# A change to a kernel

A Trainium2 kernel in Tile. Each change is traced through the code before it is run; then its result is given, and at the end why.

## The inputs

From the reference program:

~~~python
D_MODEL = 2048
BATCH = 1
SEQ = 512
DEPTH = 1
DEC_BATCH = 8
DEC_SEQ = 4
PAST_LEN = 4096
PAGE_SIZE = 128
MIX_WIDTH = D_MODEL
ATTN_WIDTH = MIX_WIDTH // 2
POOL_WIDTH = MIX_WIDTH - ATTN_WIDTH
HEAD_DIM = 64
N_HEADS_A = ATTN_WIDTH // HEAD_DIM
DILATED_CONFIGS = ((128, 1), (512, 4), (2048, 16))
MAX_WINDOW = max(w for w, _ in DILATED_CONFIGS)
BLOCK = 128
POOL_WINDOWS = (2, 4, 8, 16)
N_POOL_GROUPS = len(POOL_WINDOWS)
POOL_GROUP_DIM = POOL_WIDTH // N_POOL_GROUPS
POOL_STATE = max(POOL_WINDOWS) - 1
NUM_BUCKETS = 32
MAX_DISTANCE = MAX_WINDOW
D_FF = -(-8 * D_MODEL // (3 * 256)) * 256
IN_COLS = 3 * ATTN_WIDTH + POOL_WIDTH
EPS = 1e-6
kernel_name = "hymba_dilated_pool_decoder_step"
_drawn_inputs = setup_inputs
def setup_inputs(seed: int = 0) -> dict:
    key = jax.random.key(seed)
    ks = jax.random.split(key, 16)
    win_cache = min(MAX_WINDOW, PAST_LEN)
    nrm = jax.random.normal
    f32 = jnp.float32
    return {
        "x_prompt": nrm(ks[0], (BATCH, SEQ, D_MODEL), f32),
        "x_sample": nrm(ks[1], (DEC_BATCH, DEC_SEQ, D_MODEL), f32),
        "cache_k": nrm(ks[2], (DEPTH, DEC_BATCH, win_cache, N_HEADS_A, HEAD_DIM), f32),
        "cache_v": nrm(ks[3], (DEPTH, DEC_BATCH, win_cache, N_HEADS_A, HEAD_DIM), f32),
        "state_pool": nrm(ks[4], (DEPTH, DEC_BATCH, POOL_STATE, POOL_WIDTH), f32),
        "rel_bias": 0.5 * nrm(ks[5], (NUM_BUCKETS, N_HEADS_A), f32),
        "norm_mix": 1.0 + 0.05 * nrm(ks[6], (DEPTH, D_MODEL), f32),
        "w_in": nrm(ks[7], (DEPTH, D_MODEL, IN_COLS), f32) * D_MODEL ** -0.5,
        "w_pool": nrm(ks[8], (DEPTH, N_POOL_GROUPS, POOL_GROUP_DIM, POOL_GROUP_DIM), f32) * POOL_GROUP_DIM ** -0.5,
        "pool_scale": 1.0 + 0.05 * nrm(ks[9], (DEPTH, POOL_WIDTH), f32),
        "w_out": nrm(ks[10], (DEPTH, MIX_WIDTH, D_MODEL), f32) * MIX_WIDTH ** -0.5,
        "norm_ffn": 1.0 + 0.05 * nrm(ks[11], (DEPTH, D_MODEL), f32),
        "w_gate": nrm(ks[12], (DEPTH, D_MODEL, D_FF), f32) * D_MODEL ** -0.5,
        "w_up": nrm(ks[13], (DEPTH, D_MODEL, D_FF), f32) * D_MODEL ** -0.5,
        "w_down": nrm(ks[14], (DEPTH, D_FF, D_MODEL), f32) * D_FF ** -0.5,
        "norm_final": 1.0 + 0.05 * nrm(ks[15], (D_MODEL,), f32),
    }
def setup_inputs(seed=0):
    import zlib
    import numpy as np
    out = dict(_drawn_inputs(seed))
    spreads = {}
    factors = {}
    for name, (base, spread) in spreads.items():
        noise = np.random.default_rng([zlib.crc32(name.encode()), seed]).standard_normal(out[name].shape)
        drawn = base * np.exp(spread * noise) if base else spread * noise
        out[name] = __import__('jax').numpy.asarray(drawn.astype(out[name].dtype))
    for name, factor in factors.items():
        out[name] = (out[name] * factor).astype(out[name].dtype)
    return out
~~~

## The kernel

This version passes the check below. Parts that the changes do not touch are left out, as marked.

~~~python
import math
from collections import deque
from contextlib import ExitStack
import numpy as np
import concourse.bass as bass
import concourse.tile as tile
from concourse import mybir
F32 = mybir.dt.float32
F32R = mybir.dt.float32r
AF = mybir.ActivationFunctionType
ALU = mybir.AluOpType
AX = mybir.AxisListType
PSUM = bass.MemoryType.PSUM
DRAM = bass.MemoryType.DRAM
P = 128
DM = 2048
KT = DM // P
SEQ = 512
DB, DT = 8, 4
NS = DB * DT
TOK = SEQ + NS
HALF = TOK // 2
H, DH = 16, 64
FF = 5632
NFF = FF // P
NB = 32
WC = 2048
EPS = 1e-6
NEG = -1.0e30
CONFIGS = ((128, 1), (512, 4), (2048, 16))
POOL_W = (2, 4, 8, 16)
PST = 15
KEYS = [i for i in range(WC - 512) if i % 16 < DT] + list(range(WC - 512, WC))
NK = len(KEYS)
NJ = NK // P
NL = NK + NS
HL = NL // 2
# ... lines 38 to 45 stand in the diff
    v = np.log(np.float32(d) / np.float32(NB // 2)) / np.float32(math.log(WC / (NB // 2))) * np.float32(NB // 2)
    return min(NB // 2 + int(v), NB - 1)
def mult(d):
    return sum(1 for w, s in CONFIGS if 0 <= d <= w and d % s == 0)
def split12(x):
    m, e = np.frexp(np.float64(x))
    hi = np.ldexp(np.round(m * 4096) / 4096, e)
    return np.float32(hi), np.float32(np.float64(x) - hi)
def constants():
    c = {}
    c33 = np.zeros((NB + 1, 640), np.float32)
    for x in range(640):
        d = 511 - x
        n = mult(d)
        if n:
            c33[bucket(d), x] = 1.0
            c33[NB, x] = math.log(n)
        else:
            c33[NB, x] = NEG
    c["c33"] = c33
    boh = np.zeros((P, NL), np.float32)
    brow = np.zeros((16, NL), np.float32)
    for k in range(NL):
        for t in range(DT):
            d = WC + t - KEYS[k] if k < NK else t - (k - NK) % DT
            n = mult(d)
# ... lines 72 to 81 left out
    r = np.arange(P)
    rh, rb, rl, rt = r // 64, r // 8 % 8, r // 4 % 2, r % 4
    sel = np.zeros((16, P), np.float32)
# ... lines 85 to 89 left out
    c["delta"] = (r[:, None] // NB == np.arange(DT)[None]).astype(np.float32)
    vm = (rb[:, None, None] % 4 == np.arange(4)[None, :, None]) & (rl[:, None, None] == np.arange(P)[None, None] // 64)
    c["vmask"] = vm.astype(np.float32)
    c["sel64"] = ((rh * 32 + rb * 4 + rt)[:, None] == np.arange(64)[None]).astype(np.float32)
    c["rcnt"] = np.ascontiguousarray(np.broadcast_to(1.0 / np.arange(1, 17, dtype=np.float32), (P, 16)))
    c["ident"] = np.eye(P, dtype=np.float32)
    return c
class Stream:
    def __init__(self, nc, pool, units, width, ahead_dma, ahead_prep, held):
        self.nc, self.pool, self.units, self.width = nc, pool, units, width
        self.ahead_dma, self.ahead_prep, self.held = ahead_dma, ahead_prep, held
        self.nd = self.nh = self.np = self.nu = 0
        self.lead = 1
        self.raw, self.parts = {}, {}
    def load(self, upto):
        while self.nd < min(len(self.units), upto):
            ap = self.units[self.nd]
            t = self.pool.tile([P, self.width, P], F32, tag="raw", name="raw", bufs=self.ahead_dma)
            self.nc.sync.dma_start(t[:, :ap.shape[1]], ap)
            self.raw[self.nd] = (t, ap.shape[1])
            self.nd += 1
    def prep(self, upto):
        nc = self.nc
        bufs = self.ahead_prep + self.held + 1
        upto = min(len(self.units), upto)
        while self.np < upto:
            while self.nh < min(len(self.units), self.np + 1 + self.lead):
                self.load(self.nh + 1)
                t, n = self.raw.pop(self.nh)
                hi = self.pool.tile([P, self.width, P], F32R, tag="whi", name="whi", bufs=bufs)
                nc.scalar.activation(hi[:, :n], t[:, :n], AF.Copy)
                self.parts[self.nh] = (t, hi, n)
                self.nh += 1
            t, hi, n = self.parts[self.np]
            lo = self.pool.tile([P, self.width, P], F32R, tag="wlo", name="wlo", bufs=bufs - 1)
            nc.vector.tensor_sub(lo[:, :n], t[:, :n], hi[:, :n].bitcast(F32))
            self.parts[self.np] = (hi, lo, n)
            self.np += 1
    def next(self):
        self.prep(self.nu + 1 + self.ahead_prep)
        self.load(self.np + self.ahead_dma)
        return self.take()
    def take(self):
        r = self.parts.pop(self.nu)
        self.nu += 1
        return r
def program(ctx, tc, a):
    nc = tc.nc
    ctx.enter_context(tc.manual_schedule())
    def pool(name, side="left", **k):
        return tc.tile_pool(name=name, bufs=1, side=side, **k)
    cst = ctx.enter_context(pool("cst"))
    dr = ctx.enter_context(tc.tile_pool(name="dr", bufs=1, space=DRAM))
    pacc = ctx.enter_context(tc.tile_pool(name="pacc", bufs=1, space=PSUM))
    dma = nc.sync.dma_start
# ... lines 145 to 150 left out
    fd = dr.tile([H, 640], F32, name="fd")
    mixd = [dr.tile([P, TOK], F32, name=f"mixd{i}") for i in range(KT)]
    x1d = [dr.tile([P, TOK], F32, name=f"x1d{i}") for i in range(KT)]
    def two(t):
        return t.rearrange("p (a b) -> p a b", a=2)
    def acc_tile():
        return pacc.tile([P, 2, 512], F32, tag="acc", name="acc", bufs=2)
    def mm3(acc, wh, wl, xh, xl, i, kt, start, stop):
        for h in range(2):
            c = slice(h * HALF, (h + 1) * HALF)
            o = acc[:, h, :HALF]
            nc.tensor.matmul(o, wh[:, i, :], xh[:, kt, c], start=start, stop=False)
            nc.tensor.matmul(o, wh[:, i, :], xl[:, kt, c], start=False, stop=False)
            nc.tensor.matmul(o, wl[:, i, :], xh[:, kt, c], start=False, stop=stop)
    eps = cst.tile([P, 1], F32, name="eps")
    nc.gpsimd.memset(eps, EPS)
    first = cst.tile([P, 1], F32, name="first")
    nc.scalar.activation(first, eps, AF.Copy)
    def inv_rms_steps(pool, ssum, banks, out=None):
# ... lines 170 to 173 left out
        for k, c in enumerate(cols):
# ... lines 175 to 181 left out
        nc.vector.scalar_tensor_tensor(s, s, -0.5, v, op0=ALU.mult, op1=ALU.mult)
        nc.vector.scalar_tensor_tensor(r, s, 1.5, r, op0=ALU.add, op1=ALU.mult)
        yield
        yield
        for k, c in enumerate(cols):
            f = k * P
            w = min(P, n - f)
            o = banks[1][:, f:f + w] if f + w <= 512 else banks[0][:, :w]
            nc.tensor.matmul(o, r[:, k:k + 1].to_broadcast([P, P]), ident[:, f - c:f - c + w], start=True, stop=True)
        yield
        if out is not None:
            nc.vector.tensor_copy(out[:, :512], banks[1])
            nc.vector.tensor_copy(out[:, 512:], banks[0][:, :n - 512])
    def inv_rms(*args):
        for _ in inv_rms_steps(*args):
            pass
    UW = 4
    NU = KT // UW
    u_order = U_ORDER
    order = []
    for hp in range(8):
        order += [hp, 8 + hp, 16 + hp]
    order += [24 + ft for ft in u_order]
    col = lambda w, nt, u: w[nt][:, UW * u:UW * u + UW, :]
    units = []
    for u in range(NU):
        units += [col(a["w_in"], nt, u) for nt in order[:2]]
    for nt in order[2:]:
        units += [col(a["w_in"], nt, u) for u in range(NU)]
# ... lines 211 to 217 stand in the diff
    hp_ = pa.enter_context(pool("hp"))
    hH = hp_.tile([P, KT, TOK], F32R, name="hH")
    hL = hp_.tile([P, KT, TOK], F32R, name="hL")
    rinv = hp_.tile([P, TOK], F32, name="rinv")
    ep = pa.enter_context(pool("ep"))
    psx = ExitStack()
    pS = psx.enter_context(tc.tile_pool(name="pS", bufs=1, space=PSUM))
    qT, kT, vT, spl = {}, {}, {}, {}
    def q_out(hp, acc):
        qT[hp] = ep.tile([P, TOK], F32, name="qT", tag="tA")
        nc.vector.scalar_tensor_tensor(two(qT[hp]), acc[:, :, :HALF], DH ** -0.5, two(rinv), op0=ALU.mult, op1=ALU.mult)
    def k_out(hp, acc):
        kT[hp] = ep.tile([P, TOK], F32, name="kT", tag="tB")
        nc.vector.tensor_mul(two(kT[hp]), acc[:, :, :HALF], two(rinv))
        dma(a["k"][hp], kT[hp])
    def project(acc):
        for u in range(NU):
            wh, wl, _ = ws.next()
            for i in range(UW):
                kt = UW * u + i
                mm3(acc, wh, wl, hH, hL, i, kt, kt == 0, kt == KT - 1)
                yield
    accq, acck = acc_tile(), acc_tile()
    with pool("st", side="right") as sp:
        rb33 = sp.tile([NB + 1, H], F32, name="rb33")
# ... lines 243 to 246 left out
        f_sb = ep.tile([H, 640], F32, name="f_sb", tag="pm")
        ssum = sp.tile([P, TOK], F32, name="ssum")
        xts = [None] * KT
        def load_x(lo, hi):
            for kt in range(lo, hi):
                xts[kt] = sp.tile([P, TOK], F32, name="xt", tag="xt", bufs=KT)
                dma(xts[kt], a["xT"][kt])
        def norm_step(kt):
            x = xts[kt]
            gcol = gains[:, 0, kt:kt + 1]
            nc.scalar.activation(hH[:, kt, :], x, AF.Copy, scale=gcol)
            nc.vector.scalar_tensor_tensor(hL[:, kt, :], x, gcol, hH[:, kt, :].bitcast(F32), op0=ALU.mult,
                                           op1=ALU.subtract)
        def square_step(kt):
            if kt == 0:
                nc.scalar.activation(ssum, xts[kt], AF.Square)
            else:
                sq = sp.tile([P, TOK], F32, name="sq", tag="sq", bufs=2)
                nc.scalar.activation(sq, xts[kt], AF.Square)
                nc.vector.tensor_add(ssum, ssum, sq)
        load_x(0, 1)
        ws.load(2)
        load_x(1, 4)
        ws.load(4)
        load_x(4, 8)
        ws.lead = 0
        norm_step(0)
        ws.prep(2)
        norm_step(1)
        ws.load(6)
        load_x(8, 12)
        for u in range(NU):
            wq, wk = ws.take(), ws.take()
            for i in range(UW):
                kt = UW * u + i
# ... lines 282 to 285 left out
                if i >= 2:
                    ws.prep(2 * u + 1 + i)
                    ws.load(2 * u + 5 + i)
                if kt == 3:
                    load_x(12, KT)
                for acc, w in ((accq, wq), (acck, wk)):
                    mm3(acc, w[0], w[1], hH, hL, i, kt, kt == 0, kt == KT - 1)
# ... lines 293 to 300 left out
        ws.lead = 1
# ... lines 302 to 305 left out
        for i, _ in enumerate(project(accv)):
# ... lines 307 to 315 left out
    at = ra.enter_context(pool("at", side="right"))
# ... lines 317 to 366 left out
        for _ in range(4):
# ... lines 368 to 562 left out
        for _ in range(3):
# ... lines 564 to 626 left out
    def pool_weights(g):
        raw = wpp[g]
# ... lines 629 to 635 left out
        for _ in range(2):
# ... lines 637 to 651 left out
    def run(gen, n=10 ** 6):
        r = 0
        for _ in range(n):
            r = next(gen, -1)
            if r == -1:
                return -1
        return r or 0
# ... lines 659 to 668 left out
    def tick(lo, hi):
# ... lines 670 to 679 left out
        while samples and clock["s"] < (d - S_FROM) * S_STEPS / (S_TO - S_FROM):
            r = run(samples[0], 1)
            if r < 0:
                samples.popleft()
            elif r == 0:
                break
            clock["s"] += 1
    for hp in range(8):
        for out in (q_out, k_out, v_out):
            acc = accv
            if hp:
                acc = acc_tile()
                for _ in project(acc):
                    tick(SPAN * hp, SPAN * hp + SPAN - 2)
            if hp or out is v_out:
                out(hp, acc)
# ... lines 696 to 698 left out
        prompt.append(prompt_steps(hp))
        if hp % 2:
            samples.append(sample_steps(hp // 2))
    pool_load(u_order[0] // 2)
    state_load(u_order[0])
    dma(psc, a["pool_scale"])
    dma(rcnt, a["rcnt"])
    def to_dram(kt, m):
        dma(mixd[kt], m)
    def mix_in(kt, t):
        nc.scalar.activation(mH[:, kt], t, AF.Copy)
        nc.vector.tensor_sub(mL[:, kt], t, mH[:, kt].bitcast(F32))
    staged = deque()
    def mix_load():
        if mixes:
            kt = mixes.popleft()
            t = mx.tile([P, TOK], F32, name="mst", tag="mt", bufs=5)
            dma(t, mixd[kt])
            staged.append((kt, t))
    pb = ExitStack()
    ctx_b = ctx.enter_context(ExitStack())
    mixes = deque()
    pools = deque()
    pp = [pS, 1]
    for n, ft in enumerate(u_order):
        if n == 6:
            finish(prompt)
            while samples:
                run(samples.popleft())
            ra.close()
            psx.close()
            mx = ctx_b.enter_context(pool("mx", side="right"))
            mp = pb.enter_context(pool("mp", side="right"))
            mH = mp.tile([P, KT, TOK], F32R, name="mH")
            mL = mp.tile([P, KT, TOK], F32R, name="mL")
            pp[:] = [pb.enter_context(tc.tile_pool(name="pw", bufs=1, space=PSUM)), 2]
            mixes.extend(list(range(8)) + [8 + f for f in u_order[:4]])
            for _ in range(4):
                mix_load()
        acc = acc_tile()
        for i, _ in enumerate(project(acc)):
            tick(8 * SPAN, 8 * SPAN + 3 * KT)
            if pools and run(pools[0], 1) < 0:
                pools.popleft()
            if staged and i % 2 and (n > 6 or i > 5):
                mix_in(*staged.popleft())
                mix_load()
        if n % 2 == 0:
            pool_weights(ft // 2)
        elif n < 7:
            pool_load(u_order[n + 1] // 2)
        pools.append(u_out(ft, acc))
        run(pools[0], 1)
        if n % 2:
            pools.append(pool_out(ft // 2, pp, to_dram if n < 4 else mix_in))
    m_order = list(range(8)) + [8 + f for f in u_order]
    HK = KT // 2
    B11, B21, T2, T1, T3, T4 = range(6)
    bH = bL = None
    HF = NFF // 2
# ... lines 759 to 767 stand in the diff
            self.seq = [x for n, x in enumerate(seq) if x[0] < len(pairs) and x not in seq[:n]]
            self.np = self.nh = self.nl = 0
            self.q, self.s, self.parts, self.bank, self.cp = {}, {}, {}, {}, {}
            self.later = deque()
        def load(self, upto):
# ... lines 773 to 801 stand in the diff
                nc.vector.tensor_sub(lo, x, hi.bitcast(F32))
# ... lines 803 to 814 stand in the diff
                    x = r("a11")
                elif p == self.P2:
# ... lines 817 to 826 stand in the diff
                    x = self.q.pop((i, "s1", u))
                elif p == self.P7:
                    x = self.q.pop((i, "s3", u))
                elif p == self.P4:
                    x = self.q.pop((i, "a22", u))
                else:
                    x = new("s4")
                    nc.vector.tensor_add(x, self.q.pop((i, "a12", u)), self.s.pop((i, u)))
                hi = wpa.tile([P, UW, P], F32R, tag="whi", name="whi", bufs=5)
                nc.scalar.activation(hi, x, AF.Copy)
                self.parts[self.nh] = (x, hi)
# ... lines 838 to 872 stand in the diff
    def ff_out(wn, i, p, o):
        if p == wn.P1:
            cur[i] = (fp if i % 4 == 0 else mx).tile([P, 2, TOK], F32, name="gu", tag="h" if i % 2 == 0 else "t")
        r = cur[i]
        c = lambda x, y: r[:, x, y * HALF:(y + 1) * HALF]
        if p in (wn.P1, wn.P6, wn.P7):
            t = fp.tile([P, HALF], F32, name="cp", tag=f"cp{p}")
            nc.scalar.activation(t, o, AF.Copy)
            wn.cp[i, p] = t
        if p == wn.P2:
            nc.vector.tensor_add(c(0, 0), o, wn.cp.pop((i, wn.P1)))
        elif p == wn.P7:
            nc.vector.scalar_tensor_tensor(c(1, 1), wn.bank[i, "Z"][:, :HALF], -1.0, wn.cp.pop((i, wn.P7)),
                                           op0=ALU.mult, op1=ALU.subtract)
        elif p == wn.P4:
            nc.scalar.activation(c(1, 0), o, AF.Copy, scale=-1.0)
        elif p == wn.P3:
            nc.vector.tensor_add(c(0, 1), o, wn.cp.pop((i, wn.P6)))
            for n in range(2):
                wn.later.append(lambda n=n: nc.vector.tensor_mul(r[:, n], r[:, n], rinv2))
            if i % 2 == 0:
                wn.later.append(lambda: nc.scalar.activation(r, r, AF.Silu))
            else:
                g = cur.pop(i - 1)
                del cur[i]
                for n in range(2):
                    wn.later.append(lambda n=n: nc.vector.tensor_mul(g[:, n], g[:, n], r[:, n]))
                wn.later.append(lambda: dma(gd[i // 2], g))
    xs = {}
    nts = [nt for i in range(HK) for nt in (i, i + HK)]
    def load_x2(n):
        if n < KT:
            xs[n] = mx.tile([P, TOK], F32, name="xr", tag="mt", bufs=5)
            dma(xs[n], a["xT"][nts[n]])
    later = deque()
    def flush(n=10 ** 6):
# ... lines 909 to 915 stand in the diff
        acc = acc_tile()
        for u in range(NU):
            wh, wl, _ = ws.next()
            flush(3)
            if n == KT - 1 and u == 0:
                for w in ("a11", "a12"):
                    wn.load_unit(0, w, 0)
                    wn.load_unit(0, w, 1)
            if n == KT - 1 and u == NU - 1:
                wn.prep(2)
            for i in range(UW):
                j = UW * u + i
                if pools and run(pools[0], 1) < 0:
                    pools.popleft()
                mm3(acc, wh, wl, mH, mL, i, m_order[j], j == 0, j == KT - 1)
        if bH is None:
            assert not pools
            pa.close()
            bp = ctx_b.enter_context(pool("bp"))
            bH = [bp.tile([P, HK, HALF], F32R, name=f"bH{i}", tag=f"bH{i}") for i in range(6)]
            bL = [bp.tile([P, HK, HALF], F32R, name=f"bL{i}", tag=f"bL{i}") for i in range(6)]
            rinv2 = bp.tile([P, TOK], F32, name="rinv2")
            ssum2 = bp.tile([P, TOK], F32, name="ssum2")
        if n == KT - 1:
            wn.prep(3)
        x1 = mx.tile([P, TOK], F32, name="x1", tag="mt", bufs=5)
        nc.vector.tensor_add(two(x1), acc[:, :, :HALF], two(xs.pop(n)))
        dma(x1d[nt], x1)
        if n % 2 == 0:
            h = mx.tile([P, 2, TOK], F32, name="h", tag="h")
        later.append(lambda n=n, nt=nt, h=h, x1=x1:
                     nc.scalar.activation(h[:, n % 2], x1, AF.Copy, scale=gains[:, 1, nt:nt + 1]))
        def square(n=n, x1=x1):
            if n == 0:
                nc.scalar.activation(ssum2, x1, AF.Square)
            else:
                sq = mx.tile([P, TOK], F32, name="sq2", tag="mt", bufs=5)
                nc.scalar.activation(sq, x1, AF.Square)
                later.append(lambda: nc.vector.tensor_add(ssum2, ssum2, sq))
        later.append(square)
        if n % 2:
            t = mx.tile([P, 4, HALF], F32, name="t", tag="t")
            q = lambda i, j, h=h: h[:, i, j * HALF:(j + 1) * HALF]
            subs = [(q(0, 0), 1.0, q(0, 1)), (q(1, 1), -1.0, t[:, 0]), (q(1, 1), 1.0, q(0, 1)), (q(1, 0), -1.0, t[:, 1])]
            xs6 = [q(0, 0), q(1, 0), t[:, 1], t[:, 0], t[:, 2], t[:, 3]]
            k = n // 2
            high = lambda b, k=k, x=xs6: nc.scalar.activation(bH[b][:, k], x[b], AF.Copy)
            low = lambda b, k=k, x=xs6: nc.vector.tensor_sub(bL[b][:, k], x[b], bH[b][:, k].bitcast(F32))
            sub = lambda i, s=subs, t=t: nc.vector.scalar_tensor_tensor(t[:, i], *s[i], op0=ALU.mult, op1=ALU.subtract)
            todo = [(high, B11), (high, B21), (sub, 0), (sub, 1), (low, B11), (low, B21), (high, T2), (high, T1),
                    (low, T2), (low, T1), (sub, 2), (sub, 3), (high, T3), (high, T4), (low, T3), (low, T4)]
            later.extend([lambda f=f, x=x: f(x) for f, x in todo])
    flush(8)
    wn.prep(4)
# ... lines 970 to 976 stand in the diff
    for w in ("a11", "a12"):
        for u in range(2):
            wn.load_unit(1, w, u)
    wn.load(1)
    b22H = fp.tile([P, HK, HALF], F32R, name="b22H")
    b22L = fp.tile([P, HK, HALF], F32R, name="b22L")
    for p, n in ((wn.P1, B11), (wn.P2, B21), (wn.P6, T2), (wn.P5, T1), (wn.P7, T3), (wn.P4, T4)):
        ops[p] = (bH[n], bL[n])
    ops[wn.P3] = (b22H, b22L)
    b22 = {}
    rms = deque()
    def between(n):
        if n in (1, 2):
            flush(5)
        if n == 3:
            racc = acc_tile()
            rms.append(inv_rms_steps(fp, ssum2, (racc[:, 0], racc[:, 1]), rinv2))
        if rms and run(rms[0], 1) < 0:
            rms.popleft()
        if 1 <= n < 5:
            for k in (2 * n - 2, 2 * n - 1):
                b22[k] = mx.tile([P, HALF], F32, name="b22", tag="mt", bufs=5)
                dma(b22[k], x1d[HK + k][:, HALF:])
        if 3 <= n < 7:
            for k in (2 * n - 6, 2 * n - 5):
                gcol = gains[:, 1, HK + k:HK + k + 1]
# ... lines 1003 to 1015 stand in the diff
            return lambda: nc.vector.tensor_sub(gL[:, f], t, gH[:, f].bitcast(F32))
# ... lines 1017 to 1023 stand in the diff
            dma(t, gd[ff % HF][:, ff // HF])
            staged.append((f % UW, t, groups[-1]))
            if low:
                low()
                low = None
            if len(staged) > 2:
                low = split()
            yield
        while low or staged:
            if low:
# ... lines 1034 to 1102 stand in the diff
        nc.vector.tensor_mul(o, o, rinv3[:, None, :].to_broadcast([P, n, HALF]))
        dma(a["y"][nt:nt + n, :, h * HALF:(h + 1) * HALF].rearrange("n p c -> p n c"), o)
    for h in range(2):
        c = slice(h * HALF, (h + 1) * HALF)
        for nt in range(KT):
            if h == 0:
                last_load(nt + 3)
                last_high(nt + 2)
                last_low(nt + 1)
            o = acc4()[:, 0, :HALF]
            wh, wl = lastw[nt // 4]
            for i in range(UW):
                j = nt % 4 * UW + i
                nc.tensor.matmul(o, wh[:, j], gH[:, i, c], start=(i == 0), stop=False)
                nc.tensor.matmul(o, wh[:, j], gL[:, i, c], start=False, stop=False)
                nc.tensor.matmul(o, wl[:, j], gH[:, i, c], start=False, stop=(i == UW - 1))
            x = x2[:, nt, c]
            nc.vector.tensor_add(x, o, x)
            if squares:
                nc.vector.tensor_add(*squares.popleft())
# ... lines 1123 to 1129 stand in the diff
            if todo and nt > 1:
                todo.popleft()()
        racc = acc_tile()
        rms = inv_rms_steps(fq, ssum3[:, c], (racc[:, 0], racc[:, 1]))
        todo.extend([lambda r=rms: next(r, None)] * 4)
        todo.extend([lambda r=racc[:, 1, :HALF], h=h, nt=nt: scaled(r, h, nt, 2) for nt in range(0, KT, 2)])
    nc.vector.tensor_add(*squares.popleft())
    while todo:
        todo.popleft()()
def kernel(**inputs):
    import concourse.bacc as bacc
    from concourse.bass_utils import run_bass_kernel_spmd
    i = {k: np.asarray(v) for k, v in inputs.items()}
    con = np.ascontiguousarray
    def tiles(w):
        k, n = w.shape
        return con(w.reshape(k // P, P, n // P, P).transpose(2, 1, 0, 3))
    x = np.concatenate([i["x_prompt"][0], i["x_sample"].reshape(NS, DM)], 0)
    ins = constants()
    ins["xT"] = con(x.T.reshape(KT, P, TOK))
    ins["w_in"] = tiles(i["w_in"][0])
    wo = i["w_out"][0].reshape(KT, P, DM)
    ins["w_out"] = tiles(wo[list(range(8)) + [8 + f for f in U_ORDER]].reshape(DM, DM))
    ins["w_gate"] = tiles(i["w_gate"][0])
    ins["w_up"] = tiles(i["w_up"][0])
    ins["w_down"] = tiles(i["w_down"][0].reshape(NFF, P, DM)[F_ORDER].reshape(FF, DM))
    ins["w_pool"] = con(i["w_pool"][0].reshape(4, 2, P, 256).transpose(2, 0, 1, 3))
    ins["pool_scale"] = con(i["pool_scale"][0].reshape(8, P).T)
    g = np.stack([i["norm_mix"][0], i["norm_ffn"][0], i["norm_final"]])
# ... lines 1159 to 1163 left out
    ins["ck0"], ins["ck1"] = con(ck[..., :HL]), con(ck[..., HL:])
    cv = i["cache_v"][0][:, KEYS].reshape(DB, NJ, P, 4, 2, P)
    ins["cv"] = con(cv.transpose(3, 1, 2, 4, 0, 5)).reshape(4, NJ, P, 2, DB * P)
    outs = {"y": (KT, P, TOK), "k": (8, P, TOK), "v": (8, P, TOK), "pp": (8, P, PST), "sp": (8, P, DB, PST)}
# ... lines 1168 to 1171 left out
    with tile.TileContext(nc) as tc, ExitStack() as ctx:
        program(ctx, tc, a)
    res = run_bass_kernel_spmd(nc, [ins], core_ids=[0]).results[0]
    y = res["y"].reshape(DM, TOK).T
    k = res["k"].reshape(H * DH, TOK).T
    v = res["v"].reshape(H * DH, TOK).T
    pp = res["pp"].reshape(8 * P, PST).T
    sp = res["sp"].reshape(8 * P, DB, PST).transpose(1, 2, 0)
    return (con(y[:SEQ])[None], con(y[SEQ:]).reshape(DB, DT, DM),
            con(k[:SEQ]).reshape(1, 1, SEQ, H, DH), con(v[:SEQ]).reshape(1, 1, SEQ, H, DH), con(pp)[None, None],
            con(k[SEQ:]).reshape(1, DB, DT, H, DH), con(v[SEQ:]).reshape(1, DB, DT, H, DH), con(sp)[None])
~~~

## The check

Each version is built for the chip and then run in the instruction-level simulator with its race detector on. The run must end, and the outputs must be finite and agree with the reference within bounds. A version can fail by a data race, a semaphore race, a deadlock, NaN or inf, wrong values, a read of memory that it has not written, or a refusal by the build. The simulator fills memory that was never written with NaN and refuses most reads of bytes that still belong to an earlier tile. Tile gives a tile its slot at its first write; tiles of one tag take their slots in the order in which the code first writes them, while other ready work may be reordered; a deadlock over slots is found when the kernel is built.

## Change 1, to the kernel above

~~~diff
--- before.py
+++ after.py
@@ -38,8 +38,8 @@
 NK1 = HL - NS
 PIECE = 2048
 U_ORDER = [6, 7, 4, 5, 2, 3, 0, 1]
-CHUNK = 12
-F_ORDER = list(range(12)) + list(range(22, 34)) + list(range(12, 21)) + list(range(34, 37)) + [21] + list(range(37, 44))
+PARTS = ((False, 0, 8), (True, 8, 8), (False, 16, 4), (True, 20, 8), (False, 28, 4), (True, 32, 8), (False, 40, 4))
+F_ORDER = [22 * h + c // 2 + i for _, c, n in PARTS for h in range(2) for i in range(n // 2)]
 def bucket(d):
     if d < NB // 2:
         return max(d, 0)
@@ -211,7 +211,6 @@
     for i in range(KT // 2):
         for nt in (i, i + KT // 2):
             units += [col(a["w_out"], nt, u) for u in range(NU)]
-    chunks = [(0, CHUNK), (CHUNK, CHUNK), (2 * CHUNK, CHUNK), (3 * CHUNK, UW), (3 * CHUNK + UW, UW)]
     pa = ExitStack()
     wpa = ctx.enter_context(pool("wpa"))
     ws = Stream(nc, wpa, units, UW, 4, 2, 2)
@@ -759,9 +758,10 @@
     class Winograd:
         P1, P2, P6, P5, P7, P4, P3 = range(7)
         ORDER = (P2, P6, P5, P7, P1, P4, P3)
-        def __init__(self, pairs, raw, ops, sums, out):
-            self.pairs, self.raw, self.ops, self.sums, self.out = pairs, raw, ops, sums, out
-            seq = [(0, self.P1), (0, self.P2), (1, self.P1), (1, self.P2)]
+        def __init__(self, pairs, n_units, raw, ops, sums, out, cold):
+            self.pairs, self.nu, self.raw, self.ops, self.sums, self.out = pairs, n_units, raw, ops, sums, out
+            self.cold = cold
+            seq = [(0, self.P1), (0, self.P2), (1, self.P1), (1, self.P2)] if cold else [(0, self.P1)]
             for i in range(len(pairs)):
                 for p in self.ORDER:
                     seq.append((i + 1, p) if p == self.P1 else (i, p))
@@ -773,29 +773,30 @@
             while self.nl < min(upto, len(self.pairs)):
                 i = self.nl
                 for what in ("a11", "a12", "s1", "s3", "a22"):
-                    for u in range(2):
+                    for u in range(self.nu):
                         self.load_unit(i, what, u)
                 self.nl += 1
         def load_unit(self, i, what, u):
             if (i, what, u) in self.q:
                 return
-            pool, tag, bufs = self.raw[{(0, "a12"): "a11", (1, "a11"): "a12"}.get((i, what), what)]
+            swap = {(0, "a12"): "a11", (1, "a11"): "a12"} if self.cold else {}
+            pool, tag, bufs = self.raw[swap.get((i, what), what)]
             t = pool.tile([P, UW, P], F32, name=what, tag=tag, bufs=bufs)
-            w, n0, n1 = self.pairs[i]
+            w, n0, n1, k1, k2 = self.pairs[i]
             def part(r, c):
-                k = (HK if c == 2 else 0) + UW * u
+                k = (k2 if c == 2 else k1) + UW * u
                 return w[n1 if r == 2 else n0][:, k:k + UW, :]
             terms = {"a11": ((1, 1),), "a12": ((1, 2),), "a22": ((2, 2),), "s1": ((2, 1), (2, 2)),
                      "s3": ((2, 1), (1, 1))}[what]
             dma(t, part(*terms[0]))
-            if i:
+            if i or not self.cold:
                 for x in terms[1:]:
                     nc.gpsimd.dma_start(t, part(*x), accum_op=ALU.add)
             self.q[i, what, u] = t
         def prep(self, upto):
-            upto = min(upto, 2 * len(self.seq))
+            upto = min(upto, self.nu * len(self.seq))
             while self.np < upto:
-                while self.nh < min(2 * len(self.seq), self.np + 2) and self.ready(self.nh):
+                while self.nh < min(self.nu * len(self.seq), self.np + 2) and self.ready(self.nh):
                     self.high()
                 x, hi = self.parts[self.np]
                 lo = wpa.tile([P, UW, P], F32R, tag="wlo", name="wlo", bufs=4)
@@ -803,12 +804,12 @@
                 self.parts[self.np] = (hi, lo)
                 self.np += 1
         def ready(self, n):
-            (i, p), u = self.seq[n // 2], n % 2
+            (i, p), u = self.seq[n // self.nu], n % self.nu
             needs = {self.P1: "a11", self.P2: "a12", self.P6: "a22"}
             return p not in needs or (i, needs[p], u) in self.q
         def high(self):
             if True:
-                (i, p), u = self.seq[self.nh // 2], self.nh % 2
+                (i, p), u = self.seq[self.nh // self.nu], self.nh % self.nu
                 r = lambda what: self.q[i, what, u]
                 new = lambda tag: self.sums.tile([P, UW, P], F32, name=tag, tag=tag, bufs=2)
                 if p == self.P1:
@@ -817,10 +818,10 @@
                     x = r("a12")
                 elif p == self.P6:
                     x = self.s[i, u] = new("s2")
-                    if i == 0:
+                    if i == 0 and self.cold:
                         nc.vector.tensor_add(r("s1"), r("s1"), r("a22"))
                     nc.vector.tensor_add(x, r("s1"), r("a11"))
-                    if i == 0:
+                    if i == 0 and self.cold:
                         nc.vector.tensor_add(r("s3"), r("s3"), r("a11"))
                     del self.q[i, "a11", u]
                 elif p == self.P5:
@@ -838,35 +839,36 @@
                 self.nh += 1
         def run(self, between=None):
             for n, (i, p) in enumerate(self.seq):
-                if p == self.P1 and i != 1:
+                if p == self.P1 and not (self.cold and i == 1):
                     self.load(i + 2)
-                if (i, p) == (0, self.P4):
+                if (i, p) == (0, self.P4) and self.cold:
                     self.load(3)
                 name = {self.P2: "Y", self.P5: "Z", self.P3: "Z"}.get(p, "X")
                 start = p in (self.P1, self.P2, self.P5)
                 if start:
                     self.bank[i, name] = pC.tile([P, 512], F32, name=name, tag=name, bufs=2 if name == "X" else 1)
                 o = self.bank[i, name][:, :HALF]
-                bh, bl = self.ops(p)
-                for u in range(2):
-                    self.prep(2 * n + u + 3)
+                for u in range(self.nu):
+                    self.prep(self.nu * n + u + 3)
                     ahead = self.nh - 1
-                    if self.later and self.seq[ahead // 2][1] not in (self.P6, self.P7, self.P3):
+                    if self.later and self.seq[ahead // self.nu][1] not in (self.P6, self.P7, self.P3):
                         self.later.popleft()()
-                    wh, wl = self.parts.pop(2 * n + u)
+                    wh, wl = self.parts.pop(self.nu * n + u)
                     for j in range(UW):
                         k = UW * u + j
-                        first, last = start and k == 0, k == HK - 1
-                        nc.tensor.matmul(o, wh[:, j], bh[:, k], start=first, stop=False, skip_group_check=True)
-                        nc.tensor.matmul(o, wh[:, j], bl[:, k], start=False, stop=False, skip_group_check=True)
-                        nc.tensor.matmul(o, wl[:, j], bh[:, k], start=False, stop=last, skip_group_check=True)
+                        bh, bl = self.ops(p, k)
+                        first, last = start and k == 0, k == UW * self.nu - 1
+                        nc.tensor.matmul(o, wh[:, j], bh, start=first, stop=False, skip_group_check=True)
+                        nc.tensor.matmul(o, wh[:, j], bl, start=False, stop=False, skip_group_check=True)
+                        nc.tensor.matmul(o, wl[:, j], bh, start=False, stop=last, skip_group_check=True)
                 if between:
                     between(n)
                 self.out(self, i, p, o)
     fc = ExitStack()
+    pcx = ExitStack()
     pC = None
     gd = [dr.tile([P, 2, TOK], F32, name=f"gd{i}") for i in range(HF)]
-    pairs = [(a[w], p, p + HF) for p in range(HF) for w in ("w_gate", "w_up")]
+    pairs = [(a[w], p, p + HF, 0, HK) for p in range(HF) for w in ("w_gate", "w_up")]
     raws = {"a11": (wpa, "raw", 4)}
     ops = {}
     cur = {}
@@ -909,7 +911,7 @@
         while later and n:
             later.popleft()()
             n -= 1
-    wn = Winograd(pairs, raws, lambda p: ops[p], None, ff_out)
+    wn = Winograd(pairs, 2, raws, lambda p, k: [x[:, k] for x in ops[p]], None, ff_out, True)
     load_x2(0)
     for n, nt in enumerate(nts):
         load_x2(n + 1)
@@ -970,7 +972,7 @@
     flush(3)
     pb.close()
     fp = fc.enter_context(pool("fp", side="right"))
-    pC = fc.enter_context(tc.tile_pool(name="pC", bufs=1, space=PSUM))
+    pC = pcx.enter_context(tc.tile_pool(name="pC", bufs=1, space=PSUM))
     for w in ("a12", "s1", "s3", "a22"):
         raws[w] = (fp, w, 4)
     wn.sums = fp
@@ -1003,13 +1005,11 @@
                 nc.scalar.activation(b22H[:, k], b22[k], AF.Copy, scale=gcol)
                 nc.vector.scalar_tensor_tensor(b22L[:, k], b22[k], gcol, b22H[:, k].bitcast(F32), op0=ALU.mult,
                                                op1=ALU.subtract)
-    ws2 = Stream(nc, wpa, [a["w_down"][nt][:, k:k + UW, :] for c, n in chunks[:-1] for nt in range(KT)
-                           for k in range(c, c + n, UW)], UW, 4, 2, 2)
-    parts = {}
-    def load_g(ci):
-        c0, n = chunks[ci]
-        groups, staged = [], deque()
-        parts[ci] = groups
+    def stream(c0, n):
+        return Stream(nc, wpa, [a["w_down"][nt][:, k:k + UW, :] for nt in range(KT) for k in range(c0, c0 + n, UW)],
+                      UW, 4, 2, 2)
+    def load_g(c0, n, tags, groups):
+        staged = deque()
         def split():
             f, t, (gH, gL) = staged.popleft()
             nc.scalar.activation(gH[:, f], t, AF.Copy)
@@ -1017,7 +1017,7 @@
         low = None
         for f in range(n):
             if f % UW == 0:
-                b = 3 * (ci % 2) + f // UW
+                b = tags[f // UW]
                 groups.append(tuple(bp.tile([P, UW, TOK], F32R, name=f"g{x}{b}", tag=f"b{x}{b}") for x in "HL"))
             t = mx.tile([P, TOK], F32, name="gst", tag="mt", bufs=5)
             ff = F_ORDER[c0 + f]
@@ -1034,69 +1034,153 @@
                 low()
             low = split() if staged else None
             yield
-    g0 = load_g(0)
+    PLACE = {Winograd.P1: 0, Winograd.P2: 1, Winograd.P3: 2, Winograd.P5: 3, Winograd.P6: 4, Winograd.P7: 5,
+             Winograd.P4: 6}
+    def load_pairs(c0, out):
+        raw = {}
+        def load(j):
+            if j < UW:
+                raw[j] = [mx.tile([P, TOK], F32, name="gst", tag="mt", bufs=5) for _ in range(2)]
+                for h, t in enumerate(raw[j]):
+                    dma(t, gd[F_ORDER[c0 + j]][:, h])
+        load(0)
+        yield
+        for j in range(UW):
+            load(j + 1)
+            m0, m1 = raw.pop(j)
+            b11, b12, b21, b22 = m0[:, :HALF], m0[:, HALF:], m1[:, :HALF], m1[:, HALF:]
+            H, L = (bp.tile([P, 7, HALF], F32R, name=f"o{x}{j}", tag=f"b{x}{2 + j}") for x in "HL")
+            out.append((H, L))
+            t = mx.tile([P, 4, HALF], F32, name="to", tag="ht"[j % 2])
+            sub = lambda i, x, f, y: nc.vector.scalar_tensor_tensor(t[:, i], x, f, y, op0=ALU.mult, op1=ALU.subtract)
+            views = [(H[:, 0], L[:, 0], b11), (two_of(H[:, 1:3]), two_of(L[:, 1:3]), m1),
+                     (two_of(H[:, 3:]), two_of(L[:, 3:]), two_of(t))]
+            high = lambda i: nc.scalar.activation(views[i][0], views[i][2], AF.Copy)
+            low = lambda i: nc.vector.tensor_sub(views[i][1], views[i][2], views[i][0].bitcast(F32))
+            high(0)
+            sub(0, b11, 1.0, b12)
+            sub(1, b22, -1.0, t[:, 0])
+            yield
+            high(1)
+            sub(2, b22, 1.0, b12)
+            sub(3, b21, -1.0, t[:, 1])
+            yield
+            high(2)
+            low(0)
+            low(1)
+            yield
+            low(2)
+            yield
+    def two_of(t):
+        return t.rearrange("p a b -> p (a b)")
+    first_groups = []
+    g0 = load_g(0, PARTS[0][2], (0, 1), first_groups)
+    ws2 = stream(0, PARTS[0][2])
     N1 = len(wn.seq)
     def between1(n):
         between(n)
         if n == N1 - 2:
             ws2.load(4)
         if n >= N1 - 8:
-            run(g0, 2)
+            run(g0, 1)
     wn.run(between1)
     ws2.prep(2)
     fc.close()
     fq = ctx.enter_context(pool("fq", side="right"))
-    pac2 = ctx.enter_context(tc.tile_pool(name="pac2", bufs=1, space=PSUM))
     x2 = fq.tile([P, KT, TOK], F32, name="x2")
     ssum3 = fq.tile([P, TOK], F32, name="ssum3")
+    raws2 = {"a11": (wpa, "raw", 4)}
+    for w in ("a12", "s1", "s3", "a22"):
+        raws2[w] = (fq, w, 3)
+    def down_out(wn, i, p, o):
+        q = lambda x, y: x2[:, i + x * HK, y * HALF:(y + 1) * HALF]
+        if p in (wn.P1, wn.P2):
+            nc.vector.tensor_add(q(0, 0), o, q(0, 0))
+        elif p in (wn.P6, wn.P3):
+            nc.vector.tensor_add(q(0, 1), o, q(0, 1))
+        elif p in (wn.P5, wn.P7):
+            nc.vector.tensor_sub(q(1, 1), q(1, 1), o)
+        else:
+            nc.vector.tensor_sub(q(1, 0), q(1, 0), o)
+    LAST = PARTS[-1][1]
+    lastw, lastr = {}, {}
+    def last_load(nt):
+        if nt < KT:
+            lastr[nt] = wpa.tile([P, UW, P], F32, tag="raw", name="raw", bufs=4)
+            dma(lastr[nt], a["w_down"][nt][:, LAST:, :])
+    def last_high(nt):
+        if nt < KT:
+            if nt % 4 == 0:
+                b = 1 + nt // 4
+                lastw[nt // 4] = [bp.tile([P, 17, P], F32R, name=f"w{x}{b}", tag=f"b{x}{b}") for x in "HL"]
+            nc.scalar.activation(lastw[nt // 4][0][:, nt % 4 * UW:(nt % 4 + 1) * UW], lastr[nt], AF.Copy)
+    def last_low(nt):
+        if nt < KT:
+            h, l = (x[:, nt % 4 * UW:(nt % 4 + 1) * UW] for x in lastw[nt // 4])
+            nc.vector.tensor_sub(l, lastr.pop(nt), h.bitcast(F32))
+    def plain(n, groups, ws, steps, ahead):
+        for nt in range(KT):
+            if ws is ws2:
+                dma(x2[:, nt], x1d[nt])
+            acc = acc_tile()
+            for u in range(n // UW):
+                if ws is ws2 and nt == 0:
+                    run(g0, 10 ** 6 if u == n // UW - 1 else 2)
+                wh, wl, _ = ws.next()
+                if nt == KT - 1 and u == n // UW - 1:
+                    ahead.prep(2)
+                gH, gL = groups[u]
+                for i in range(UW):
+                    k = UW * u + i
+                    mm3(acc, wh, wl, gH, gL, i, i, k == 0, k == n - 1)
+            if nt >= KT - 2:
+                ahead.load(nt - KT + 3)
+            if wn.later:
+                for _ in range(min(2, len(wn.later))):
+                    wn.later.popleft()()
+            else:
+                run(steps, 10 ** 6 if nt == KT - 1 else 2 if ws is ws2 or nt == 0 else 1)
+            nc.vector.tensor_add(two(x2[:, nt]), acc[:, :, :HALF], two(x2[:, nt]))
+    groups, ws = first_groups, ws2
+    for ci in range(1, len(PARTS) - 1, 2):
+        c0 = PARTS[ci][1]
+        slots = []
+        wp = Winograd([(a["w_down"], i, i + HK, c0, c0 + UW) for i in range(HK)], 1, raws2,
+                      lambda p, k, s=slots: [x[:, PLACE[p]] for x in s[k]], fq, down_out, False)
+        plain(PARTS[ci - 1][2], groups, ws, load_pairs(c0, slots), wp)
+        _, c1, n1 = PARTS[ci + 1]
+        groups, end = [], ci == len(PARTS) - 2
+        g = load_g(c1, n1, ((ci // 2) % 2,), groups)
+        ws = None if end else stream(c1, n1)
+        NS_ = len(wp.seq)
+        def between2(n, g=g, ws=ws, left=NS_):
+            left -= n + 1
+            if 4 <= n and n % 4 == 0:
+                run(g, 1)
+            if end:
+                if 1 <= left <= 3:
+                    last_load(3 - left)
+                if left < 2:
+                    last_high(1 - left)
+            elif left == 3:
+                ws.load(4)
+            elif left == 1:
+                ws.prep(1)
+        wp.run(between2)
+        run(g)
+        if end:
+            last_low(0)
+        else:
+            ws.prep(2)
+    pcx.close()
+    pac2 = ctx.enter_context(tc.tile_pool(name="pac2", bufs=1, space=PSUM))
     flip = [0]
     def acc4():
         flip[0] ^= 1
         if flip[0]:
             return pac2.tile([P, 2, 512], F32, tag="acc2", name="acc2", bufs=2)
         return acc_tile()
-    lastw, lastr = {}, {}
-    def last_load(nt):
-        if nt < KT:
-            lastr[nt] = wpa.tile([P, UW, P], F32, tag="raw", name="raw", bufs=4)
-            dma(lastr[nt], a["w_down"][nt][:, chunks[-1][0]:, :])
-    def last_high(nt):
-        if nt < KT:
-            if nt % 4 == 0:
-                b = (1, 2, 4, 5)[nt // 4]
-                lastw[nt // 4] = [bp.tile([P, 17, P], F32R, name=f"w{x}{b}", tag=f"b{x}{b}") for x in "HL"]
-            nc.scalar.activation(lastw[nt // 4][0][:, nt % 4 * UW:(nt % 4 + 1) * UW], lastr[nt], AF.Copy)
-    def last_low(nt):
-        if nt < KT:
-            h, l = (x[:, nt % 4 * UW:(nt % 4 + 1) * UW] for x in lastw[nt // 4])
-            nc.vector.tensor_sub(l, lastr.pop(nt), h.bitcast(F32))
-    for ci, (c0, n) in enumerate(chunks[:-1]):
-        groups = parts.pop(ci)
-        ahead = load_g(ci + 1)
-        for nt in range(KT):
-            if ci == 0:
-                dma(x2[:, nt], x1d[nt])
-            acc = acc4()
-            for u in range(n // UW):
-                if ci == nt == 0:
-                    run(g0, 10 ** 6 if u == n // UW - 1 else 2)
-                wh, wl, _ = ws2.next()
-                gH, gL = groups[u]
-                for i in range(UW):
-                    k = UW * u + i
-                    mm3(acc, wh, wl, gH, gL, i, i, k == 0, k == n - 1)
-            if nt > 0:
-                run(ahead, 1)
-            if ci == 0 and wn.later:
-                wn.later.popleft()()
-            nc.vector.tensor_add(two(x2[:, nt]), acc[:, :, :HALF], two(x2[:, nt]))
-            if ci == len(chunks) - 2 and nt >= KT - 3:
-                last_load(nt - KT + 3)
-                if nt == KT - 1:
-                    last_high(0)
-                    last_high(1)
-                    last_low(0)
-    (gH, gL), = parts.pop(len(chunks) - 1)
+    (gH, gL), = groups
     todo, squares = deque(), deque()
     def scaled(rinv3, h, nt, n):
         o = x2[:, nt:nt + n, h * HALF:(h + 1) * HALF]
@@ -1123,7 +1207,7 @@
             if nt == 0:
                 nc.scalar.activation(ssum3[:, c], x, AF.Square)
             else:
-                sq = fq.tile([P, HALF], F32, name="sq3", tag="sq3", bufs=2)
+                sq = mx.tile([P, HALF], F32, name="sq3", tag="mt", bufs=5)
                 nc.scalar.activation(sq, x, AF.Square)
                 squares.append((ssum3[:, c], ssum3[:, c], sq))
             nc.scalar.activation(x, x, AF.Copy, scale=gains[:, 2, nt:nt + 1])
~~~

### Trace

1. Hunks in order.
 - `PARTS` and `F_ORDER` replace `CHUNK`; `chunks` is dropped.
 - `Winograd` gains `n_units`, `cold` and five-field pairs, and `ops(p, k)` now returns operands per k.
 - `pC` moves to its own stack `pcx`.
 - `load_g` takes tags and a list. `load_pairs` is new: mx tags mt, h, t; bp tags b2..b5.
 - The down projection alternates `plain` (acc banks) with `Winograd` (X, Y, Z banks), adding into `x2`.
 - `fq` gains raw and sum tiles. `pac2` opens later. `sq3` moves to tag mt.

2. Order of the FF rows. The parts start at 0, 8, 16, 20, 28, 32, 40 and end at 44. Each gives `22*h + c//2 + i`: part 0 gives 0..3, 22..25; part 1 gives 4..7, 26..29; the last gives 20, 21, 42, 43. This is a permutation of 44, and the host reorders `w_down` by it. For a True part, columns c0..c0+3 are h=0 and c0+4..c0+7 are h=1, the same tile index. `gd[F_ORDER[c0 + j]][:, h]` with j<4 matches `k1=c0`, `k2=c0+UW`.

3. Does the algebra hold? `s1=a21+a22`, `s3=a21+a11`, `s2=s1+a11`, `s4=a12+s2`. In `load_pairs`, t0=b11-b12, t1=-b22-t0, t2=b22-b12, t3=-b21-t1. `PLACE` gives P1 b11, P2 b21, P3 b22, P5 t0, P6 t1, P7 t2, P4 t3, the same assignment as B11, B21, T1, T2, T3, T4 in the FF code. Bank X holds P1, then +P6, +P7, +P4; Y holds P2; Z holds P5, then +P3.
 `down_out` adds X1 and Y into (0,0), X16 and Z53 into (0,1), and subtracts Z5 and X167 from (1,1) and X1674 from (1,0). `ff_out` forms the same four with the same signs. Z is read after P5, before P3 adds to it. Values agree.

4. Accumulation bits. `first = start and k == 0` is set once per bank tile, and X, Y, Z are separate bank-sized tiles. The skill page on PSUM says only a TensorE write changes the bits, so VectorE reads in the middle leave the bits as they are. `last` is k == 3 for one unit.

5. PSUM room. `pacc` takes 4 banks, `pC` takes 2+1+1. `plain` uses only `acc_tile()`. `pac2` needs 4 and opens after `pcx.close()`. Eight in all at each point.

6. Warm sequence, nu=1: indices 0 P1(0), 1 P2, 2 P6, 3 P5, 4 P7, 5 P1(1), 6 P4, 7 P3, ... 56 entries. `prep(n+3)` leads `high` to index n+3. Is a11(1) present for index 5 at n=2? `ahead.load(2)` at nt=15 put it there. a11(2) is high at n=9, loaded at n=5. a11(3) is high at n=16, loaded at n=12. `ahead.prep(2)` at nt=15 makes highs 0,1,2 and needs pair 0 only, loaded at nt=14. Satisfied.

7. Three slots for a12, s1, s3, a22: at P1(2), pair 3 loads while pairs 1 and 2 are live. Pair 0's a12 was last read by the s4 add, whose high is emitted before. So the fourth tile waits on an instruction already written. The last pair's P1 loads nothing.

8. Tag raw, 4 slots. The stream with 32 units has everything prepped by nt=14 (`prep(32)`); the 16-unit one also reaches 16. So a11(0) finds slots whose readers are written. At left==3 (n=52) `ws.load(4)` takes four; a11(7) was read by the P6 at index 51, whose high came at n=48. The end case loads 0, 1, 2 at left 3, 2, 1, then 3 after `last_low(0)`. No cycle.

9. Tags whi (5) and wlo (4). At `ahead.prep(2)` one stream unit is held: 1+3 whi, 1+2 wlo. In `run`, n..n+3 whi is 4, wlo 3. At n=54 `ws.prep(1)` adds two whi to the one left. Fits.

10. bp tags. g0 writes b0 from n=N1-6; the last P1 is N1-9, so B11 is finished. Tag b1's first split is at N1-2, after the last P2 at N1-6. The o tiles take b2..b5, the T operands, after `wn.run`. Later groups use tags 0, 1, 0. `lastw[0]` uses b1 at left==1: its previous user, the group of part 4, was read in the preceding `plain`. `lastw[1..3]` use b2..b4 after `wp.run`. Widths: 7·272·4 = 7616, and 8704 for the others.

11. Are all operand tiles filled before use? `load_pairs` has 17 yields. First plain: nt 0..2 empty `wn.later` (5 entries), then 2 per trip gives 24. Later plain: 2+14, and nt=15 drains. Each row writes all 7 places of H and L. g0: 8 steps in `between1`, 2 more at u=0 complete low 0..6, and u=1 drains, so groups are ready. `run(g)` drains the later ones.

12. mx tags. `wn.later` still holds pair 42/43 work on h and t, and its final DMA is written at nt=2; the first `to` tile comes at nt=3. gd[21] is first loaded in the last part. Tag mt holds at most 2+2 in `load_pairs`, and load_g is drained beforehand. `sq3` needs two at most.

13. Was fp closed too soon? i=43 and 42 both live in mx (`i % 4 == 0` alone picks fp), and rinv2 in bp.

14. Space, in bytes, final phase: wpa 8192+10240+8192=26624; bp 12·8704+4352=108800; mx 10880+8704=19584; fq 34816+2176+24576+8192=69760. Sum 224768, plus cst and the small inv_rms tiles. This exceeds the about 208 KiB derived from a 16 KiB scratch. But the passing kernel holds bp, mx, wpa and mp (69632) together: 224640 plus cst. So its scratch must be smaller; the deciding lines are left out. The growth over that proven total is 128 bytes plus inv_rms columns, inside 229376 with about 4.6 KB for cst, the scratch and the rest. Open, but small.

15. Legality. `down_out` reads one PSUM tensor per VectorE instruction, and the new casts write F32R from ScalarE and VectorE in SBUF. The accumulating DMAs go on gpsimd, as the skill page on DMA requires, each after the plain load of the same tile, an order Tile adds. `x2` is loaded in the first plain only, before its adds.

16. Weighing. No fault is found. The riskiest new access is the reuse of tags b2..b5 by the pair operands, closed by `wp.run` having written every matmul before the next `load_pairs`. The remaining doubt is the SBUF total of step 14. The forecast is a pass.

Verdict before the run: it passes the check (chance of passing: 80 in 100).

### Result

The version passed the check. It also gave the right result on a Trainium2 chip.

## Why change 1 passed

A near version deadlocked:

~~~text
DeadlockException: Deadlock detected!
Tile to_21164 (needed by I-21166, InstTensorScalarPtr from kernel.py::1055) is waiting for a slot of tag 'h' of pool 'mx' (bufs=1); all of that tag's slots are held by gu_20503.
Tile raw_21176 (needed by I-21177, InstDMACopy from kernel.py::108) is waiting for a slot of tag 'raw' (without tag= or offset=, a tile's tag is its name) of pool 'wpa' (bufs=4); all of that tag's slots are held by raw_21093, raw_21095, raw_21097, raw_21128.
[cut]
~~~

From that version to this one:

~~~diff
--- before.py
+++ after.py
@@ -1136,7 +1136,9 @@
             if nt >= KT - 2:
                 ahead.load(nt - KT + 3)
-            run(steps, 10 ** 6 if nt == KT - 1 else 2 if nt == 0 else 1)
-            if ws is ws2 and wn.later:
-                wn.later.popleft()()
+            if wn.later:
+                for _ in range(min(2, len(wn.later))):
+                    wn.later.popleft()()
+            else:
+                run(steps, 10 ** 6 if nt == KT - 1 else 2 if ws is ws2 or nt == 0 else 1)
             nc.vector.tensor_add(two(x2[:, nt]), acc[:, :, :HALF], two(x2[:, nt]))
     groups, ws = first_groups, ws2
~~~

The fragile place is the reuse of mx tags `h` and `t`. `ff_out` gives pair 42 a `gu` tile on `h` and pair 43 one on `t`, both in mx since neither index divides by 4. After `wn.run`, five closures remain in `wn.later`: two multiplies by `rinv2`, two multiplies of `g`, and `dma(gd[i // 2], g)`. Until they are written, these tiles still have uses to come.

`load_pairs` first writes `to` on `h` in its second step, through `sub(0, ...)`. The near version ran two steps at nt=0 before any closure was popped. Its message says that `to_21164` waits for tag `h` (bufs=1), held by `gu_20503`. The uses that would free that tile are written later, with vector multiplies behind the waiting vector `sub`. The `raw` wait is likely a consequence: its readers queue behind the stuck work. The message does not name that link.

Here `if wn.later:` pops 2, 2 and 1 closures at nt 0, 1 and 2, and the `else` branch starts `load_pairs` only at nt=3. Two steps per trip then give 24 calls by nt=14 for 17 yields, and nt=15 drains.

The deciding rule comes from the message and the known slot behaviour: a tile's remaining uses must be written before the next tile of a full tag is first written, where those uses stand behind that first write in its engine's written order or depend on work that does. The result confirms the build, the simulator run and the chip run.

The trace in hindsight. The forecast was right. Step 12 decided it, with step 11's count: five entries, emptied by nt=2, and the first `to` tile at nt=3. Step 16 ranked the reuse of b2..b5 as the riskiest access, while the near version broke on tag `h`, which step 12 had closed.

Recounted: 56 entries in the warm sequence, 17 yields, 224768 bytes against 224640. Step 14 rested on left-out lines for `cst` and the inv_rms tiles; the pass settles that the space suffices.

To carry over. When a new generator takes single-slot tags still held by deferred closures of an earlier phase, count the closures left and check that the last one is written before the generator's first write to that tag.
